# A change to a kernel

A Trainium2 kernel in raw Bass. Each change is traced through the code before it is run; then its result is given, and at the end why.

## The inputs

From the reference program:

~~~python
D_MODEL = 1024
BATCH = 1
SEQ = 512
DEPTH = 2
N_MIXERS = 2
CHUNK = 64
RMS_EPS = 1e-6
RWKV_HEAD = 64
RWKV_HEADS = D_MODEL // RWKV_HEAD
DECAY_LORA = max(32, int(round(1.8 * D_MODEL ** 0.5 / 32)) * 32)
A_LORA = max(32, int(round(1.8 * D_MODEL ** 0.5 / 32)) * 32)
GATE_LORA = max(32, int(round(0.6 * D_MODEL ** 0.8 / 32)) * 32)
GN_EPS = 64e-5
N_SHIFT_MIX = 6
SGU_BLOCK = 128
D_SGU = D_MODEL
SGU_GROUPS = 8
SGU_GROUP_DIM = D_SGU // SGU_GROUPS
LN_EPS = 1e-5
D_FF = -(-8 * D_MODEL // (3 * 256)) * 256
N_A = (DEPTH + 1) // N_MIXERS + (0 if N_MIXERS == 2 else 0)
N_B = DEPTH // N_MIXERS
DEPTH_2 = 1
D_MIX = D_MODEL
MLA_HEADS = 4
MLA_NOPE = 128
MLA_ROPE = 64
MLA_QK = MLA_NOPE + MLA_ROPE
MLA_V = 128
MLA_Q_LORA = 384
MLA_KV_LORA = 256
DIFF_HEADS = 4
DIFF_DQK = 64
DIFF_DV = 2 * DIFF_DQK
IN_MLA = MLA_Q_LORA + MLA_KV_LORA + MLA_ROPE
IN_DIFF_Q = DIFF_HEADS * 2 * DIFF_DQK
IN_DIFF_V = DIFF_HEADS * DIFF_DV
IN_COLS = IN_MLA + 2 * IN_DIFF_Q + IN_DIFF_V
def setup_inputs(seed=0):
    out = dict(first_inputs(seed))
    for name, value in second_inputs(seed + 1).items():
        if name != "x":
            out[name + "_2"] = value
    return out
def setup_inputs(seed=0):
    import zlib
    import numpy as np
    out = dict(_drawn_inputs(seed))
    spreads = {}
    factors = {'rwkv_w1': 2.992,
     'rwkv_w2': 2.965,
     'rwkv_gn_b': 2.947,
     'sgu_b_in': 4.106,
     'sgu_ln_b': 7.747,
     'ada_b_2': 8.0,
     'norm1_g_2': 8.0,
     'mla_q_lat_g_2': 8.0,
     'mla_w_q_up_2': 8.0,
     'mla_kv_lat_g_2': 8.0,
     'mla_w_kv_up_2': 5.291,
     'mla_q_g_2': 8.0,
     'mla_k_g_2': 8.0,
     'diff_q_g_2': 8.0,
     'diff_k_g_2': 8.0,
     'diff_lq1_2': 64.0,
     'diff_lk1_2': 64.0,
     'diff_lq2_2': 8.0,
     'diff_lk2_2': 8.0,
     'diff_subln_g_2': 8.0,
     'norm2_g_2': 8.0,
     'peer_w_q_2': 5.805,
     'peer_sub_keys_2': 5.794,
     'peer_u_2': 6.44,
     'peer_v_2': 5.791}
    for name, (base, spread) in spreads.items():
        noise = np.random.default_rng([zlib.crc32(name.encode()), seed]).standard_normal(out[name].shape)
        drawn = base * np.exp(spread * noise) if base else spread * noise
        out[name] = __import__('jax').numpy.asarray(drawn.astype(out[name].dtype))
    for name, factor in factors.items():
        out[name] = (out[name] * factor).astype(out[name].dtype)
    return out
~~~

## The kernel

This version passes the check below. Parts that the changes do not touch are left out, as marked.

~~~python
from contextlib import ExitStack
import numpy as np
import concourse.bass as bass
# ... lines 4 to 9 stand in the diff
ACT = mybir.ActivationFunctionType
AX = mybir.AxisListType
T = 512
D = 1024
NT = T // 128
KD = D // 128
BASE = 16512
KB = 1024
AT_X, AT_RAW, AT_SPLIT, AT_PHASE, AT_CONST = 0, 16, 32, 56, 194
AHEAD = 2
NJ = 128
E_HALF = float(np.exp(-0.5))
LEVELS = (1, 2, 4, 8, 16, 32, 64)
STRICT, INCL, M1T = 7, 8, 9
VEC1 = (("ng00", 8), ("ng02", 8), ("ng10", 8), ("ng12", 8), ("mix", 48), ("w0", 8), ("a0", 8), ("kk", 8),
        ("ka", 8), ("rk", 8))
VEC2 = (("bin", 8), ("adab", 48), ("n1", 8), ("n2", 8), ("qlat", 3), ("kvlat", 2), ("qg", 1), ("kg", 1),
        ("subln", 1), ("c", 8))
class Events:
    def __init__(self, make):
        self.make, self.sems, self.table = make, {}, None
        self.count, self.values, self.also = {}, {}, {}
    def sem(self, name):
        if name not in self.sems:
            self.sems[name] = self.make(f"s_{len(self.sems)}_" + name.replace(" ", "_"))
        return self.sems[name]
    def up(self, name, *key, by=1):
        self.count[name] = self.values[(name, *key)] = self.count.get(name, 0) + by
        return self.sem(name), by
    def at(self, name, *key):
        if self.table is None:
            return None, 1
        name, *key = self.also.get((name, *key), (name, *key))
        return self.sem(name), self.table[(name, *key)]
    def same(self, event, other):
        self.also[event] = other
    def counted(self):
        self.table, self.count, self.values = self.values, {}, {}
class Waits:
    def __init__(self, eng):
        self.eng, self.met = eng, {}
    def wait_ge(self, sem, value):
        if self.met.get(id(sem), 0) < value:
            self.eng.wait_ge(sem, value)
            self.met[id(sem)] = value
class Dry:
    def __getattr__(self, name):
        return lambda *a, **k: self
class Banks:
    def __init__(self, aps):
        self.aps = aps
        self.start()
    def start(self):
        self.turn, self.by, self.left = list(range(len(self.aps))), {}, [()] * len(self.aps)
    def take(self, key, *left, kept=None):
# ... lines 65 to 70 left out
        before, self.left[i], self.by[key] = self.left[i], left, i
# ... lines 72 to 115 left out
def program(nc, I, out, ctx):
    ev = Events(lambda name: ctx.enter_context(nc.semaphore(name)))
    up, at = ev.up, ev.at
# ... lines 119 to 129 left out
    def pair(name, kb, k):
        return [place(f"{name}{n}", AT_PHASE + kb + 2 * k * h, [128, k, 512], R32)[:, :, :]
                for h, n in enumerate("hl")]
    X = place("x_rows", AT_X, [128, 4, D])[:, :, :]
    raws = [place(f"raw{i}", AT_RAW + 4 * i, [128, 1024])[:, :] for i in range(4)]
    splits = [[place(f"w{n}{i}", AT_SPLIT + 8 * i + 4 * h, [128, 1024], R32)[:, :] for h, n in enumerate("hl")]
              for i in range(3)]
    psum = ctx.enter_context(nc.psum_tensor("bank", [128, 4096], F32))[:, :]
# ... lines 138 to 150 left out
    gb0 = sb("gb0", [128, D])[:, :]
# ... lines 152 to 185 left out
    for i, (n0, n1) in enumerate(((512, 1536), (0, 512), (1536, 2048), (2048, 2240))):
# ... lines 187 to 193 left out
    for c, piece in enumerate(st.pieces):
# ... lines 195 to 250 left out
    def subtracter(dve, on_dve):
        done = [0]
        def rest(upto):
            while done[0] < min(upto, N_PIECES):
# ... lines 255 to 260 left out
                dve.tensor_tensor(lo, raw_of(c), hi.bitcast(F32), ALU.subtract).then_inc(*up("w split", c))
# ... lines 262 to 264 left out
    def tiles_of(kind, groups):
        got = []
        for gi, (g0, gw, _) in enumerate(groups):
            if kind == "F":
                got.append([(gi, q, g0 - groups[0][0] + j, min(128, gw - j)) for q, j in enumerate(range(0, gw, 128))])
# ... lines 270 to 272 left out
    def pe_gemm(pe, on_pe, kind, plan, operand, ready, emptied, beside=None, apart=False):
# ... lines 274 to 276 left out
        for gi, (g0, gw, group) in enumerate(groups):
# ... lines 278 to 282 left out
            for step in steps:
                for (_, q, j, m), (b, before) in zip(tiles, got):
                    for c in step:
# ... lines 286 to 292 left out
                        for k in range(k0, k0 + kn):
# ... lines 294 to 299 left out
                            for n, (a, y) in enumerate(three):
# ... lines 301 to 317 left out
    def evac_gemm(kind, plan, ahead, take, beside=None, later=False):
        groups = st.plans[plan]
        at_piece = 0
        for gi, (_, _, group) in enumerate(groups):
# ... lines 322 to 338 left out
    row_junk = f("row junk", 4, D)
    def act_rows(act, on_act, b, rows, x_ready, take=None):
        def squares(tt):
            for what in x_ready(tt):
                on_act.wait_ge(*at(*what))
            if take and tt:
                on_act.wait_ge(*at("row squares", b, tt - 1))
            act.activation(row_junk if take else rows[:, tt, :], X[:, tt, :], ACT.Square,
                           accum_out=small[:, tt:tt + 1]).then_inc(*up("row squares", b, tt))
        def root(tt):
            c = small[:, tt:tt + 1]
            on_act.wait_ge(*at("row mean", b, tt))
            act.sqrt(c, c).then_inc(*up("act root", "row", b, tt))
# ... lines 352 to 361 left out
    def dve_rows(dve, on_dve, b, o=None, take=None, x_free=()):
        def mean(tt):
            c = small[:, tt:tt + 1]
            on_dve.wait_ge(*at("row squares", b, tt))
            dve.tensor_scalar(c, c, 1.0 / D, 1e-6, ALU.mult, ALU.add).then_inc(*up("row mean", b, tt))
        def scale(tt):
            c = small[:, tt:tt + 1]
            on_dve.wait_ge(*at("act root", "row", b, tt))
            dve.reciprocal(c, c).then_inc(*up("dve step", "row rstd", b, tt))
            on_dve.wait_ge(*at("dve step", "row rstd", b, tt))
            on_dve.wait_ge(*at("constants in"))
            dve.tensor_scalar(diag[:, tt, :], ident, c, None, ALU.mult).then_inc(*up("row scale", b, tt))
# ... lines 374 to 395 left out
    def pe_turn_rows(pe, on_pe, b, emptied):
        got = [banks.take(("rows", b, ft), *emptied(ft)) for ft in range(KD)]
        for tts, fts in ((range(3), range(4)), (range(3), range(4, 8)), ((3,), range(8))):
            for tt in tts:
                on_pe.wait_ge(*at("row scale", b, tt))
# ... lines 401 to 421 left out
    def dve_parts(dve, on_dve, b, dst, gain, shift=None, shifted=None):
        for ft in range(KD + 1):
            if shift is None and ft < KD:
                on_dve.wait_ge(*at("x rounded", "norm", b, ft))
                dve.scalar_tensor_tensor(dst[1][:, ft, :], banks["rows", b, ft], gain(ft),
                                         dst[0][:, ft, :].bitcast(F32), ALU.mult,
                                         ALU.subtract).then_inc(*up("x split", "norm", b, ft))
# ... lines 429 to 434 left out
            if shift is not None and ft:
                on_dve.wait_ge(*at("x rounded", "norm", b, ft - 1))
                to = dst[1][:, ft - 1, :]
                dve.tensor_tensor(to, like(shifted[(ft - 1) % 2], to), dst[0][:, ft - 1, :].bitcast(F32),
                                  ALU.subtract).then_inc(*up("x split", "norm", b, ft - 1))
# ... lines 440 to 452 left out
    def dve_post(dve, on_dve, b, plan, o, o_free):
        def take(gi, q, n0, n):
            for what in o_free:
                on_dve.wait_ge(*at(*what))
            on_dve.wait_ge(*at("gb0 in", b))
            on_dve.wait_ge(*at("post squares", b, gi, q))
            dve.tensor_tensor(o[:, q, n0:n0 + n], banks[plan, gi, q], gb0[:, n0:n0 + n],
# ... lines 460 to 472 left out
    lo_mid = [gb0[:, 0:512], gb0[:, 512:1024]]
# ... lines 474 to 498 left out
    def pe_keys(pe, on_pe, k):
        if k == 0:
            key_bank[:] = banks.take(("keys",), ("act root", "keys"))
            on_pe.wait_ge(*at("tables in", "heads"))
        b, before = key_bank
# ... lines 504 to 532 left out
        b, before = bonus_bank
# ... lines 534 to 536 left out
        for tt in range(NT):
# ... lines 538 to 573 left out
    def dve_sums(dve, on_dve, k):
# ... lines 575 to 584 left out
        dve.tensor_tensor(se[:, k, :], p4[:, :, 127], p4[:, :, 63], ALU.subtract).then_inc(
# ... lines 586 to 647 left out
    def pe_loras(pe, on_pe):
        got = [banks.take(("loras", q), ("lora mid", q)) for q in range(3)]
        for h_piece, xx_piece in zip(st.plans["loras h"][0][2], st.plans["loras xx"][0][2]):
            for c, parts, name in ((h_piece, xs, "h"), (xx_piece, xxs, "xx")):
# ... lines 652 to 654 left out
                for k in range(k0, k0 + kn):
                    on_pe.wait_ge(*at("x split", name, k))
                    x = parts[0][:, k, :], parts[1][:, k, :]
                    for q, ((j, m), (b, before)) in enumerate(zip(LORA_TILES, got)):
# ... lines 659 to 661 left out
                        for n, (a, y) in enumerate(((hi, x[0]), (hi, x[1]), (lo, x[0]))):
# ... lines 663 to 670 left out
        for gi, (_, _, (c,)) in enumerate(st.plans["wa2"]):
# ... lines 672 to 675 left out
            for q in range(4):
                for n, rows in enumerate((slice(0, 64), slice(64, 128))):
# ... lines 678 to 687 left out
    def dve_parts_of(dve, on_dve, name, k):
        src, dst = (h, xs) if name == "h" else (xx, xxs)
        on_dve.wait_ge(*at("x rounded", name, k))
        dve.tensor_tensor(dst[1][:, k, :], src[:, k, :], dst[0][:, k, :].bitcast(F32),
                          ALU.subtract).then_inc(*up("x split", name, k))
    def pool_scales(pool, on_pool):
        on_pool.wait_ge(*at("constants in"))
        for c in st.plans["loras xx"][0][2]:
            k0, kn = st.pieces[c][3:5]
            on_pool.wait_ge(*at(f"w in {c % 4}", c))
            for i, (a, b) in zip(LORA_MIX, LORA_COLUMNS):
                m = vecs("mix", 48)[:, 8 * i + k0:8 * i + k0 + kn]
                t = pool.tensor_tensor(raw_of(c)[:, :, a:b], raw_of(c)[:, :, a:b],
                                       m.unsqueeze(2).to_broadcast([128, kn, b - a]), ALU.mult)
# ... lines 702 to 717 left out
    def act_project(act, on_act, cast):
# ... lines 719 to 733 left out
        for q, (rows, how, to) in enumerate(((slice(0, 64), ACT.Tanh, wa_mid), (slice(0, 128), ACT.Sigmoid, lo_mid[0]),
# ... lines 735 to 783 left out
    def dve_mix_rest(dve, on_dve, i, k):
        on_dve.wait_ge(*at("x rounded", "mix", i, k))
        dve.tensor_tensor(xs[1][:, k, :], mt[k % 2], xs[0][:, k, :].bitcast(F32),
                          ALU.subtract).then_inc(*up("x split", "mix", i, k))
    def dve_project(dve, on_dve, rest):
# ... lines 789 to 793 left out
        for k in range(KD + 1):
            if k < KD:
                on_dve.wait_ge(*at("h", k))
                dve.tensor_tensor(xx[:, k, 1:T], h[:, k, 0:T - 1], h[:, k, 1:T], ALU.subtract)
# ... lines 798 to 840 left out
    first_set = [{n: f(f"{n}{q}", kb + 2 * i, 512).rearrange("p (h x) -> p h x", h=4) for i, n in enumerate(NAMES)}
                 for q, kb in enumerate((32, 48))]
# ... lines 843 to 851 left out
    id4 = ident.unsqueeze(1).to_broadcast([128, 4, 128])
    DECAYED = [("decays dve", KD - 1, "all"), ("decays act", KD - 1, 3)]
    def mk(i, n=4):
        return masks[:, i, :].unsqueeze(1).to_broadcast([128, n, 128])
# ... lines 856 to 867 left out
    def pe_scan(pe, on_pe):
        for what in DECAYED:
            on_pe.wait_ge(*at(*what))
        def grid(g, name, q):
# ... lines 872 to 876 left out
            for i, pf in enumerate(pairs(g)):
# ... lines 878 to 902 left out
        for g in range(NG):
# ... lines 904 to 914 left out
            for li in range(1, 7):
                for u, (q, hv) in enumerate(UNITS):
# ... lines 917 to 925 left out
                for u, (q, hv) in enumerate(UNITS):
# ... lines 927 to 947 left out
            for i, pf in enumerate(pairs(g)):
# ... lines 949 to 967 left out
            for i, pf in enumerate(pairs(g)):
# ... lines 969 to 979 left out
            for i, pf in enumerate(pairs(g)):
# ... lines 981 to 992 left out
            if ch < 3:
# ... lines 994 to 998 left out
                for i, pf in enumerate(pairs(g)):
# ... lines 1000 to 1010 left out
    def act_scan(act, on_act):
        on_act.wait_ge(*at("tables in", "heads"))
# ... lines 1013 to 1035 left out
        for g in range(NG):
# ... lines 1037 to 1043 left out
            for li in range(1, 7):
                for u, (q, hv) in enumerate(UNITS):
# ... lines 1046 to 1070 left out
    def dve_scan(dve, on_dve):
        on_dve.wait_ge(*at("tables in", "heads"))
# ... lines 1073 to 1121 left out
        def centre(g):
# ... lines 1123 to 1127 left out
            dve.tensor_tensor(c8, c8, mu.unsqueeze(2).to_broadcast([128, 8, 64]),
                              ALU.subtract).then_inc(*step(g, "centred"))
        def scale(g):
# ... lines 1131 to 1137 left out
            dve.tensor_tensor(c8, c8, va.unsqueeze(2).to_broadcast([128, 8, 64]),
                              ALU.mult).then_inc(*step(g, "scaled"))
        first(0)
        for g in range(NG):
# ... lines 1142 to 1149 left out
            for li in range(1, 7):
                for u, (q, hv) in enumerate(UNITS):
# ... lines 1152 to 1163 left out
            if ch < 3:
                bb = banks["s", g].rearrange("p (h x) -> p h x", h=4)
                on_dve.wait_ge(*at("state full", g))
                for q in range(2):
                    pr = slice(64 * q, 64 * q + 64)
                    t = dve.tensor_tensor(ST[pr, 4 * gp:4 * gp + 4, pr], bb[pr, :, pr],
                                          se[pr, 4 * gp:4 * gp + 4, ch].unsqueeze(2).to_broadcast([64, 4, 64]),
# ... lines 1171 to 1181 left out
    def dve_gn(eng, on, up_, done, g, chain):
# ... lines 1183 to 1188 left out
        eng.tensor_tensor(v8, v8, bonus[:, ch, 8 * gp:8 * gp + 8].unsqueeze(2).to_broadcast([128, 8, 64]), ALU.mult)
        on.wait_ge(*at("dve step", "y", g, "scaled"))
        on.wait_ge(*at("gn in"))
        eng.tensor_tensor(Yc, Yc, gb0[:, gc], ALU.mult).then_inc(*up_(chain, "gn", g, 0))
# ... lines 1193 to 1196 left out
    def pool_scan(pool, on_pool):
        on_pool.wait_ge(*at("tables in", "heads"))
# ... lines 1199 to 1224 left out
    def dve_gated(dve, on_dve, rest):
        on_dve.wait_ge(*at("y full", NG - 1))
        rest(st.plans["wo"][0][2][0] + AHEAD)
        for ft in range(KD + 1):
# ... lines 1229 to 1234 left out
            if ft:
                on_dve.wait_ge(*at("x rounded", "gated", ft - 1))
                dve.tensor_tensor(yF[1][:, ft - 1, :], gy[(ft - 1) % 2], yF[0][:, ft - 1, :].bitcast(F32),
                                  ALU.subtract).then_inc(*up("x split", "gated", ft - 1))
# ... lines 1239 to 1279 left out
    def dve_ffn(dve, on_dve, i, rest, o_prev, x_free=()):
# ... lines 1281 to 1284 left out
        def split(j):
            on_dve.wait_ge(*at("x rounded", "ffn", i, j))
            dve.tensor_tensor(a2[1][:, j, :], ffn_tmp[j % 8], a2[0][:, j, :].bitcast(F32),
                              ALU.subtract).then_inc(*up("x split", "ffn", i, j))
# ... lines 1289 to 1291 left out
                on_dve.wait_ge(*at("tile full", ("up", i, g), gi, q))
                on_dve.wait_ge(*at("gate silu", i, j))
                dve.tensor_tensor(ffn_tmp[j % 8], ffn_tmp[j % 8], banks[("up", i, g), gi, q],
                                  ALU.mult).then_inc(*up("ffn prod", i, j))
# ... lines 1296 to 1313 left out
    def sp_sgu(sp, on_sp):
# ... lines 1315 to 1320 left out
        sp.dma_start(gb0, I["sgu_ln_w"][0].partition_broadcast(128)).then_inc(*up("sgu in", by=16))
# ... lines 1322 to 1379 left out
    def dve_sgu(dve, on_dve, rest):
# ... lines 1381 to 1398 left out
        def centre(tt):
            dve.tensor_scalar(sgu_v[:, tt, :], sgu_v[:, tt, :], mv[:, tt, 0:1], small[:, 4 + tt:5 + tt],
                              ALU.subtract, ALU.mult).then_inc(*up("sgu rows", tt))
# ... lines 1402 to 1429 left out
        def split(g):
            on_dve.wait_ge(*at("x rounded", "sgu", g))
            dve.tensor_tensor(sgu_us[1][:, g, :], sgu_u[:, g, :], sgu_us[0][:, g, :].bitcast(F32),
                              ALU.subtract).then_inc(*up("x split", "sgu", g))
        for g in range(8):
# ... lines 1435 to 1437 left out
            dve.tensor_tensor(btmp[g % 2].rearrange("p (t i) -> p t i", t=4),
                              banks["sgu s", g].rearrange("p (t i) -> p t i", t=4),
                              bsb[:, g * 128:(g + 1) * 128].unsqueeze(1).to_broadcast([128, 4, 128]),
# ... lines 1441 to 1449 left out
    def pool_sgu(pool, on_pool):
        on_pool.wait_ge(*at("sgu in"))
        for tt in range(NT):
            on_pool.wait_ge(*at("sgu rows", tt))
            pool.tensor_tensor(sgu_v[:, tt, :], sgu_v[:, tt, :], gb0, ALU.mult).then_inc(*up("pool step", "sgu", tt))
# ... lines 1455 to 1475 left out
    ptm = [f("p", 83, 512), f("p", 85, 512), f("p", 28, 512), f("p", 30, 512), gb0[:, 0:512], gb0[:, 512:1024]]
# ... lines 1477 to 1501 left out
    def bc(v, n, m):
        return v.unsqueeze(2).to_broadcast([128, n, m])
    def rope(eng, on, x, n, tt, r, gain, tmp, chain, key):
        c1 = cosr[:, tt].unsqueeze(1).to_broadcast([128, n, 32])
        s1 = sinr[:, tt].unsqueeze(1).to_broadcast([128, n, 32])
# ... lines 1507 to 1511 left out
        eng.tensor_tensor(x, x, gain.unsqueeze(1).to_broadcast([128, n, 64]),
# ... lines 1513 to 1519 left out
        eng.tensor_tensor(x1, x1, ta_, ALU.subtract)
# ... lines 1521 to 1569 left out
    def pe_gate_rows(pe, on_pe, b_, col, ready):
        on_pe.wait_ge(*at(*ready))
        for hf in range(2):
# ... lines 1573 to 1575 left out
            for i in range(4):
                k = hf * 4 + i
                t = pe.matmul(b[:, i * 128:(i + 1) * 128], mod[:, col + k:col + k + 1].to_broadcast([128, 128]),
# ... lines 1579 to 1585 left out
    def pe_turn(pe, on_pe, key, sources, full, *left, kept=None):
        b, before = banks.take(key, *left, kept=kept)
        for what in before:
            on_pe.wait_ge(*at(*what))
        for i, x in enumerate(sources):
            t = pe.transpose(b[0:x.shape[1], i * 128:(i + 1) * 128], x, ident)
        t.then_inc(*up(*full))
    def pe_attn(pe, on_pe):
# ... lines 1594 to 1624 left out
        for step in range(36):
            if step == 15:
                turn_mla()
            for u, phase in phases(step):
                qt, hh = AT_UNITS[u]
                n = (qt + 1) * 128
                if phase == "soft":
# ... lines 1632 to 1641 left out
                    for i, two_ in zip(soft_ids(u), terms):
# ... lines 1643 to 1645 left out
                        for x, (l_, r__) in enumerate(two_):
# ... lines 1647 to 1737 left out
        for step in range(36):
# ... lines 1739 to 1785 left out
    def dve_attn(dve, on_dve, rest):
# ... lines 1787 to 1790 left out
        for i in range(4):
            evac_gemm("T", ("in", i), rest, copier(1, dve.tensor_copy, on_dve, ("in", i), pj[:, :, IN_AT[i]:2240]),
                      rope_beside(dve_rope_diff, dve, on_dve, ("in", i)) if i % 2 else None)
            if i == 1:
# ... lines 1795 to 1801 left out
                for tt in range(NT):
                    for n, cs in enumerate((slice(0, 384), slice(384, 640))):
# ... lines 1804 to 1806 left out
        for ft in range(5):
            on_dve.wait_ge(*at("x rounded", "lat", ft))
            dve.scalar_tensor_tensor(lat2[1][:, ft, :], banks["lat", ft],
                                     vec("qlat", ft) if ft < 3 else vec("kvlat", ft - 3),
                                     lat2[0][:, ft, :].bitcast(F32), ALU.mult,
                                     ALU.subtract).then_inc(*up("x split", "lat", ft))
# ... lines 1813 to 1821 left out
        dve.tensor_tensor(ls[:, 2:3], ls[:, 1:2], ls[:, 0:1], ALU.subtract).then_inc(*up("dve step", "lam", "diff"))
# ... lines 1823 to 1844 left out
        for step in range(36):
# ... lines 1846 to 1906 left out
        on_dve.wait_ge(*at("dve step", "subln", "rstd"))
        for u in range(16):
            qt, hh = AT_UNITS[u]
            mo = mixed_[:, qt, 512 + hh * 128:640 + hh * 128]
            on_dve.wait_ge(*at("att out", u))
            t = dve.tensor_scalar(mo, mo, ss[:, u:u + 1], 0.8, ALU.mult, ALU.mult)
        t.then_inc(*up("att subln"))
        rest(st.plans["attn out"][0][2][0] + AHEAD)
        for ft in range(8):
            on_dve.wait_ge(*at("x rounded", "attno", ft))
            dve.scalar_tensor_tensor(mF[1][:, ft, :], banks["attno", ft], vec("subln", 0) if ft >= 4 else 1.0,
                                     mF[0][:, ft, :].bitcast(F32), ALU.mult,
                                     ALU.subtract).then_inc(*up("x split", "attno", ft))
        dve_gate_rows(dve, on_dve, 5, gb0)
        def take_x(gi, q, n0, n):
            on_dve.wait_ge(*at("tile full", "attn out", gi, q))
            on_dve.wait_ge(*at("gate rows", 5, 1))
            dve.tensor_tensor(at_tmp[:, q, n0:n0 + n], banks["attn out", gi, q], gb0[:, n0:n0 + n],
                              ALU.mult).then_inc(*up("x gate", gi, q))
            on_dve.wait_ge(*at("x gate", gi, q))
            dve.tensor_tensor(X[:, q, n0:n0 + n], X[:, q, n0:n0 + n], at_tmp[:, q, n0:n0 + n],
                              ALU.add).then_inc(*up("x gated", gi, q))
        evac_gemm("T", "attn out", rest, take_x)
    def pool_attn(pool, on_pool):
        on_pool.wait_ge(*at("dve step", "mla", "rstd"))
        for tt in range(NT):
            q4, _, _, _ = mla_parts(tt)
            kp = pj[:, tt, 640:704].rearrange("p (s n) -> p s n", s=1)
            pool.tensor_tensor(q4[:, :, 0:128], q4[:, :, 0:128], bc(rs[:, tt, 0:4], 4, 128), ALU.mult)
            rope(pool, on_pool, q4[:, :, 128:192], 4, tt, rs[:, tt, 4:8], gm, wm[:, 1536:2048], "pool step",
                 ("rope", tt, 0))
            rope(pool, on_pool, kp, 1, tt, rs[:, tt, 12:13], gmk, wm[:, 2048:2560], "pool step", ("rope", tt, 1))
    peer_t = [place(f"peerh{n}", AT_PHASE + 16 * h, [128, 4, 8, 128], R32)[:, :, :, :] for h, n in enumerate("hl")]
    peer_h, peer_rows = [x.rearrange("p t k n -> p k t n") for x in peer_t], fT("peer_rows", 32)
    qT = f("peer_q", 32, 8192).rearrange("p (t s n) -> p t s n", t=4, s=16)
    qF = qT.rearrange("p t s n -> p s t n")
    y_row = f("y_row", 0, 1024)
    taken = [f("taken", kb, 1024) for kb in (16, 32, 36, 40, 44, 0, 48, 52)]
    H_BANK, PLACES = (6, 7), 5
    h_row = psum[:, 3072:4096]
    ident_r = place("ident_r", at_gb0 + 0.5625, [128, 128], R32)[:, :]
    pkn = f("pkn", 64, 2048).rearrange("p (s d) -> p s d", s=16)
    kT = f("pkT", 72, 2048).rearrange("p (s n) -> p s n", s=16)
    A5 = f("route", 80, 4096)
    sc = A5[:, 0:2048].rearrange("p (s n) -> p s n", s=16)
    at_5 = [2048]
    def piece(n):
        at_5[0] += n
        return A5[:, at_5[0] - n:at_5[0]]
    tv, ti, tif = piece(256), piece(256), piece(256)
    fv, fp = piece(128), piece(128)
    fa, fb = piece(128), piece(128)
    gt_, ii, jj = piece(128), piece(128), piece(128)
    sw, mz = piece(128), piece(16)
    cand = f("cand", 64, 2048)
# ... lines 1962 to 1969 stand in the diff
    Gd = nc.dram_tensor("coefs", [12, 128, 128 * 32], F32, kind="Internal").ap()
    Ad = nc.dram_tensor("acts", [NJ, 128, TD], F32, kind="Internal").ap()
    Vd = I["peer_v_2"][0].rearrange("(i j) d -> i j d", j=128)
    Eu = [place(f"eu{q}", AT_RAW + 4 * q, [128, 1024])[:, :] for q in range(2)]
    Et = [[place(f"et{n}{q}", AT_RAW + 8 + 8 * q + 4 * h, [128, 1024], R32)[:, :] for h, n in enumerate("hl")]
          for q in range(3)]
    Eg = [place(f"eg{q}", AT_RAW + 32 + 2 * q, [128, TD])[:, :] for q in range(2)]
    Vs = [[place(f"vs{n}{q}", AT_PHASE + 48 + 8 * q + 4 * h, [128, 1024], R32)[:, :] for h, n in enumerate("hl")]
          for q in range(4)]
    Gb = [f("gd", 80 + 12 * q, 3072) for q in range(2)]
    at_v = AT_PHASE + 104
    gl = [place(f"gl{q}", at_v + 1.5 * q, [128, TD])[:, :] for q in range(5)]
    Cb = [[place(f"coef{n}{q}", at_v + 7.5 + 3 * q + 1.5 * h, [128, TD], R32)[:, :] for h, n in enumerate("hl")]
          for q in range(4)]
    Vb = [place(f"vb{q}", at_v + 19.5 + 4 * q, [128, 1024])[:, :] for q in range(3)]
    y_tmp = [f("y", 4, 512), f("y", 6, 512)]
    SCORES_AT, EXP_AT, TURN_AT, PAIRS_AT = (0, 2, 16, 56), (8, 28, 65, 103), (0, 34, 71, 105), (0, 36, 74, 106)
    PER_TURN, LEAD = 17, 4
    DOTS_BY = ((8, 0), (16, 4), (28, 15), (36, 23), (53, 45), (65, 56), (74, 64), (91, 86), (103, 97), (123, 119))
    def dots_by(j):
        for (j0, n0), (j1, n1) in zip(DOTS_BY, DOTS_BY[1:]):
            if j0 <= j < j1:
                return n0 + (n1 - n0) * (j - j0) // (j1 - j0)
        return -LEAD if j < DOTS_BY[0][0] else DOTS_BY[-1][1]
    def turn_units(units, tt, m):
        units.until(PAIRS_AT[tt] + (m + 1) * PER_TURN // 32)
    def ring(n):
        many = 8 if n < 120 else 5
        if n < 8:
            return n, None
        for last in range(n - 1, -1, -1):
            if ring_at[last] == n % many:
                return n % many, last
    ring_at, ring_last = {}, {}
    for n in range(256):
        ring_at[n], ring_last[n] = ring(n)
    SCORED_AT, SEARCHED_AT, PAIRED_AT = (4, 8, 12), (6, 10, 14), 12
    def sp_u(sp, on_sp, j):
        if j < 2:
            on_sp.wait_ge(*at("w split", max(c for c in range(N_PIECES) if c % 4 == j)))
        else:
            on_sp.wait_ge(*at("u split", j - 2))
        sp.dma_start(Eu[j % 2], I["peer_u_2"][j]).then_inc(*up(f"u in {j % 2}", j, by=16))
    def act_u(act, on_act, j):
        on_act.wait_ge(*at(f"u in {j % 2}", j))
        if j >= 3:
            on_act.wait_ge(*at("act full", j - 3))
        else:
            on_act.wait_ge(*at("w split", N_PIECES - 1))
        act.copy(Et[j % 3][0], Eu[j % 2]).then_inc(*up("u rounded", j))
    def pool_u(pool, on_pool, j):
        on_pool.wait_ge(*at("u rounded", j))
        pool.tensor_tensor(Et[j % 3][1], Eu[j % 2], Et[j % 3][0].bitcast(F32),
                           ALU.subtract).then_inc(*up("u split", j))
    def pe_activate(pe, on_pe, j):
        tb = Et[j % 3]
        b, before = banks.take(("act", j), ("gelu", j))
# ... lines 2027 to 2030 left out
        for k in range(KD):
            for i, (un, hn) in enumerate(((0, 0), (0, 1), (1, 0))):
# ... lines 2033 to 2043 left out
    def pool_take(pool, on_pool, n):
# ... lines 2045 to 2049 left out
        if ring_last[n] is not None:
            on_pool.wait_ge(*at("row used", ring_last[n]))
        table = I["u_rows"] if n < 128 else I["peer_v_2"][0]
        pool.indirect_dma_start(taken[ring_at[n]], None, table, bass.IndirectOffsetOnAxis(
            ap=pick[:, n % 128:n % 128 + 1], axis=0)).then_inc(*up(f"row in {ring_at[n]}", n, by=16))
    def dve_dot(dve, on_dve, n):
        on_dve.wait_ge(*at(f"row in {ring_at[n]}", n))
        on_dve.wait_ge(*at("bank full", "h row", 1))
        dve.scalar_tensor_tensor(taken[ring_at[n]], taken[ring_at[n]], 1.0, h_row, ALU.mult, ALU.mult,
                                 accum_out=a_first[:, n:n + 1]).then_inc(*up("row used", n))
    def dve_sum(dve, on_dve, n):
        on_dve.wait_ge(*at(f"row in {ring_at[128 + n]}", 128 + n))
        if n == 0:
            on_dve.wait_ge(*at("dve step", "first weights"))
            on_dve.wait_ge(*at("row used", 127))
            dve.tensor_scalar(y_row, taken[ring_at[128 + n]], a_first[:, 0:1], None, ALU.mult).then_inc(
                *up("row used", 128))
        else:
            on_dve.wait_ge(*at("row used", 127 + n))
            dve.scalar_tensor_tensor(y_row, taken[ring_at[128 + n]], a_first[:, n:n + 1], y_row, ALU.mult,
                                     ALU.add).then_inc(*up("row used", 128 + n))
# ... lines 2071 to 2099 left out
            act_gelu(act, on_act, j)
        return Units(one)
    def sp_keys(sp, on_sp):
        on_sp.wait_ge(*at("x gated", 1, 3))
        sp.dma_start(pkn, I["peer_sub_keys_2"][0].rearrange("h s n d -> n (h s) d")).then_inc(*up("keys in", by=16))
        sp.dma_start(iot, I["k_iota"].partition_broadcast(128)).then_inc(*up("tables in", "iota", by=16))
    def sp_route(sp, on_sp, units):
        sp_u(sp, on_sp, 0)
        sp_u(sp, on_sp, 1)
        for tt in range(1, NT):
            for part in range(4):
                turn_units(units, tt, 8 * part + 7)
                units()
                on_sp.wait_ge(*at("staged", tt, part, 28))
                sp.dma_start(Gd[tt * 4 - 4 + part], stage[part % 2].rearrange("p j t -> p (j t)")).then_inc(
                    *up(f"coefs out {part % 2}", tt, part, by=16))
    def pe_route(pe, on_pe, units):
        def scores_of(tt, g):
            b, before = banks.take(("scores", tt, g), ("scores", tt, g))
            for what in before:
                on_pe.wait_ge(*at(*what))
            on_pe.wait_ge(*at(*copied("pkT", g)))
            for i in range(4):
                s = g * 4 + i
                on_pe.wait_ge(*at(*copied("peer q", s)))
                t = pe.matmul(b[:, i * 128:(i + 1) * 128], qT[:, tt, s, :], kT[:, s, :], start=True, stop=True)
            t.then_inc(*up("bank full", "scores", tt, g))
        def first_scores(p):
            if p in SCORED_AT:
                scores_of(0, SCORED_AT.index(p))
        pe_turn_rows(pe, on_pe, 5, lambda ft: [("norm shifted", 5, ft)])
        on_pe.wait_ge(*at("keys in"))
        for g in range(4):
            pe_turn(pe, on_pe, ("pkT", g), [pkn[:, g * 4 + i, :] for i in range(4)], ("bank full", "pkT", g),
                    copied("pkT", g))
        pe_gemm(pe, on_pe, "F", "peer q", lambda k: (peer_h[0][:, k, :], peer_h[1][:, k, :]),
                lambda k: ("x split", "norm", 5, k), lambda gi, q: [copied("peer q", 4 * gi + q)], first_scores)
        scores_of(0, 3)
        pe_gate_rows(pe, on_pe, 6, 40, ("ada done", "n2"))
        on_pe.wait_ge(*at("dve step", "ident rounded"))
        for half in range(2):
            b, before = banks.take(("h row", half), kept=H_BANK[half])
            for what in before:
                on_pe.wait_ge(*at(*what))
            for i in range(4):
                for n in range(2):
                    t = pe.matmul(b[:, i * 128:(i + 1) * 128], peer_t[n][:, 0, half * 4 + i, :], ident_r, start=n == 0,
                                  stop=n == 1)
            t.then_inc(*up("bank full", "h row", half))
        def scores(tt):
            for g in range(4):
                scores_of(tt, g)
        def pairs(tt):
            for m in range(32):
                b, before = banks.take(("g", tt, m), ("staged", tt, m // 8, m % 8 * 4))
# ... lines 2155 to 2166 stand in the diff
        scores(1)
        units.until(SCORES_AT[2])
        scores(2)
        for tt in range(1, NT):
            units.until(TURN_AT[tt])
            on_pe.wait_ge(*at("dve step", "route", tt, "weights"))
            pe_turn(pe, on_pe, ("ijg", tt), (ii, jj, gt_), ("bank full", "ijg", tt), ("onehot", 32 * tt - 1),
                    kept=PLACES)
            pairs(tt)
            if tt == 1:
                units.until(SCORES_AT[3])
                scores(3)
    def act_route(act, on_act, cast, units):
        act_rows(act, on_act, 5, peer_rows, lambda tt: [("x gated", 1, tt)])
        cast(st.plans["peer q"][0][2][0] + AHEAD)
        act_parts(act, on_act, 5, peer_h, None, shifted)
        def take_q(gi, q, n0, n):
            if q % 2 == 0:
                on_act.wait_ge(*at("tile full", "peer q", gi, q))
                act.copy(qF[:, 4 * gi + q, :, :], like(banks["peer q", gi, q], qF[:, 0, :, :])).then_inc(
                    *up("copied act", "peer q", 4 * gi + q))
        def scores_of(tt, g):
            on_act.wait_ge(*at("bank full", "scores", tt, g))
            if tt:
                on_act.wait_ge(*at("top", tt - 1, "s", 12, 4, 3))
            act.copy(sc[:, g * 4:g * 4 + 4, :], banks["scores", tt, g].rearrange("p (a b) -> p a b", a=4)).then_inc(
                *up("scores", tt, g))
        def first_scores(p):
            if p - 1 in SCORED_AT:
                scores_of(0, SCORED_AT.index(p - 1))
        for g in range(0, 4, 2):
            on_act.wait_ge(*at("bank full", "pkT", g))
            act.copy(kT[:, g * 4:g * 4 + 4, :], banks["pkT", g].rearrange("p (a b) -> p a b", a=4)).then_inc(
                *up("copied act", "pkT", g))
        evac_gemm("F", "peer q", cast, take_q, first_scores)
        scores_of(0, 3)
        act_u(act, on_act, 0)
        act_u(act, on_act, 1)
        def scores(tt):
            units.until(SCORES_AT[tt])
            for g in range(4):
                scores_of(tt, g)
        def exp(tt):
            units.until(EXP_AT[tt])
            on_act.wait_ge(*at("dve step", "route", tt, "less top"))
            act.activation(sw, sw, ACT.Exp).then_inc(*up("route exp", tt))
        def staged(tt):
            for m in range(32):
                part, q = m // 8, m % 8 * 4
                on_act.wait_ge(*at("pairs full", 32 * tt - 32 + m))
                n = 4 * tt - 4 + part
                if n >= 2:
                    on_act.wait_ge(*at(f"coefs out {part % 2}", 1 + (n - 2) // 4, (n - 2) % 4))
                act.copy(stage[part % 2][:, :, q:q + 4].rearrange("p j t -> p t j"),
                         banks["g", tt, m].rearrange("p (t j) -> p t j", t=4)).then_inc(*up("staged", tt, part, q))
# ... lines 2222 to 2225 left out
        for tt in range(1, NT):
# ... lines 2227 to 2231 left out
    def dve_route(dve, on_dve, rest, dots):
# ... lines 2233 to 2245 left out
        def top16(rows, *key):
            for step in range(5):
                if step in ((2, 4) if key[1] == "c" else (2,)):
                    dots()
                for i, (x, v, at_) in enumerate(rows):
# ... lines 2251 to 2267 left out
        fpu, au, bu = fp.bitcast(U32), fa.bitcast(U32), fb.bitcast(U32)
        fv3, sw3, g3 = [x.rearrange("p (h k) -> p h k", h=8) for x in (fv, sw, gt_)]
        def largest(tt, s0):
            on_dve.wait_ge(*at("scores", tt, s0 // 4))
            top16([(sc[:, s, :], tv[:, s * 16:s * 16 + 16], ti[:, s * 16:s * 16 + 16])
                   for s in range(s0, s0 + 4)], tt, "s", s0)
            dots()
        def best_pairs(tt, h0):
            on_dve.wait_ge(*at("top", tt, "s", 4 + 2 * h0, 4, 3))
            dve.tensor_tensor(cand4[:, h0:h0 + 4], s4[:, h0:h0 + 4, 0, :].unsqueeze(3).to_broadcast([128, 4, 16, 16]),
                              s4[:, h0:h0 + 4, 1, :].unsqueeze(2).to_broadcast([128, 4, 16, 16]), ALU.add).then_inc(
                                  *up("dve step", "route", tt, ("sums", h0)))
            on_dve.wait_ge(*at("dve step", "route", tt, ("sums", h0)))
            top16([(cand[:, h_ * 256:(h_ + 1) * 256], fv[:, h_ * 16:h_ * 16 + 16], fp[:, h_ * 16:h_ * 16 + 16])
                   for h_ in range(h0, h0 + 4)], tt, "c", h0)
        def experts(tt, did, have):
            on_dve.wait_ge(*at("top", tt, "s", 12, 4, 3))
            dve.tensor_copy(tif, ti.bitcast(U32)).then_inc(*did("places"))
            for h0 in (0, 4)[0 if tt else 1:]:
                best_pairs(tt, h0)
                dots()
            on_dve.wait_ge(*at("top", tt, "c", 4, 4, 3))
            dve.tensor_single_scalar(au, fpu, 4, ALU.logical_shift_right)
            dve.tensor_single_scalar(bu, fpu, 15, ALU.bitwise_and).then_inc(*did("which"))
            on_dve.wait_ge(*have("which"))
            dve.tensor_copy(fa, au)
            dve.tensor_copy(fb, bu).then_inc(*did("as floats"))
            on_dve.wait_ge(*have("as floats"))
            on_dve.wait_ge(*at("tables in", "iota"))
            for src, half, dst in ((fa, 0, ii), (fb, 1, jj)):
                places = src.rearrange("p (h k) -> p h k", h=8).unsqueeze(3).to_broadcast([128, 8, 16, 16])
                dve.tensor_tensor(cand4, places, iob.unsqueeze(1).unsqueeze(1).to_broadcast([128, 8, 16, 16]),
                                  ALU.is_equal).then_inc(*did(("equal", half)))
                on_dve.wait_ge(*have(("equal", half)))
                dve.tensor_tensor(cand4, cand4, f4[:, :, half, :].unsqueeze(2).to_broadcast([128, 8, 16, 16]),
                                  ALU.mult).then_inc(*did(("picked", half)))
                dots()
                on_dve.wait_ge(*have(("picked", half)))
                dve.tensor_reduce(dst, cand.rearrange("p (k a) -> p k a", a=16), AX.X,
                                  ALU.add).then_inc(*did(("index", half)))
                dots()
                on_dve.wait_ge(*have(("index", half)))
            if tt == 0:
                dve.scalar_tensor_tensor(jj, ii, 128.0, jj, ALU.mult, ALU.add).then_inc(*did("expert"))
                on_dve.wait_ge(*have("expert"))
                dve.tensor_copy(pick, jj).then_inc(*up("dve step", "picked first"))
            dve.tensor_tensor(sw3, fv3, fv3[:, :, 0:1].to_broadcast([128, 8, 16]),
                              ALU.subtract).then_inc(*did("less top"))
        def weights(tt, dst, did, have):
            on_dve.wait_ge(*at("route exp", tt))
            dve.tensor_reduce(mz[:, 0:8], sw3, AX.X, ALU.add).then_inc(*did("sum"))
            on_dve.wait_ge(*have("sum"))
            dve.reciprocal(mz[:, 0:8], mz[:, 0:8]).then_inc(*did("one over"))
            on_dve.wait_ge(*have("one over"))
            dve.tensor_tensor(dst.rearrange("p (h k) -> p h k", h=8), sw3,
# ... lines 2323 to 2339 stand in the diff
            if p in SEARCHED_AT:
                largest(0, 4 * SEARCHED_AT.index(p))
# ... lines 2342 to 2347 stand in the diff
        for tt in range(NT):
            def did(step):
                return up("dve step", "route", tt, step)
            def have(step):
                return at("dve step", "route", tt, step)
            experts(tt, did, have)
            if tt + 1 < NT:
                largest(tt + 1, 0)
                largest(tt + 1, 4)
            if tt == 0:
                dots.known = True
            weights(tt, gt_ if tt else g_first, did, have)
            if tt + 1 < NT:
                largest(tt + 1, 8)
                largest(tt + 1, 12)
            if tt:
                pairs(tt, did, have)
    ROUTED = [("pairs full", 95), ("row used", 119), ("staged", 3, 3, 28), ("coefs out 0", 3, 2), ("coefs out 1", 3, 3)]
    V_AHEAD, SUMS_AT = 4, 8
    def sp_experts(sp, on_sp, units):
        def load(j):
            if j % 8 == 0:
                if j >= 16:
                    on_sp.wait_ge(*at("coef prod", j - 9))
                sp.dma_start(Gb[j // 8 % 2].rearrange("p (h x) -> p h x", h=12),
                             Gd.rearrange("h i x -> i h x")[:, :, 32 * j:32 * j + 256]).then_inc(
                                 *up(f"coefs in {j // 8 % 2}", j // 8, by=16))
            if j >= 3:
                on_sp.wait_ge(*at("v split", j - 3))
            sp.dma_start(Vb[j % 3], Vd[:, j, :]).then_inc(*up(f"v in {j % 3}", j, by=16))
            on_sp.wait_ge(*at(f"act out {j % 2}", j))
            if j >= 5:
                on_sp.wait_ge(*at("coef split", j - 5))
            sp.dma_start(gl[j % 5], Ad[j]).then_inc(*up(f"acts in {j % 5}", j, by=16))
        units.until(NJ - V_AHEAD)
        for what in ROUTED:
            on_sp.wait_ge(*at(*what))
        for j in range(V_AHEAD - 1):
            load(j)
            units()
        units.until(NJ)
        sp_store(sp, on_sp, NJ - 1)
        for j in range(V_AHEAD - 1, NJ):
            load(j)
    def pe_experts(pe, on_pe, units):
        units.until(NJ)
        banks.back(PLACES)
        ys = {}
        for tt in range(1, NT):
            for n in range(2):
                ys[tt, n] = banks.take(("y", tt, n))
        def add(j, tt, n, last):
            b, before = ys[tt, n]
            if j == 0:
                for what in before:
# ... lines 2403 to 2405 left out
            for i, (cn, vn) in enumerate(((0, 0), (0, 1), (1, 0))):
# ... lines 2407 to 2414 left out
        for tt in range(1, NT):
# ... lines 2416 to 2418 left out
    def act_experts(act, on_act, units):
# ... lines 2420 to 2433 left out
        for j in range(V_AHEAD - 1, NJ):
            parts(j)
            if j == SUMS_AT - 2:
                on_act.wait_ge(*at("row used", 127))
                act.activation(a_first, a_first, ACT.Gelu).then_inc(*up("first gelu"))
    def dve_experts(dve, on_dve, dots):
# ... lines 2440 to 2445 left out
        def v_rest(j):
            on_dve.wait_ge(*at("v rounded", j))
            dve.tensor_tensor(Vs[j % 4][1], Vb[j % 3], Vs[j % 4][0].bitcast(F32),
                              ALU.subtract).then_inc(*up("v split", j))
# ... lines 2450 to 2454 left out
        for j in range(NJ):
# ... lines 2456 to 2458 left out
            dve.tensor_tensor(Cb[j % 4][1], gl[j % 5], Cb[j % 4][0].bitcast(F32),
                              ALU.subtract).then_inc(*up("coef split", j))
# ... lines 2461 to 2473 left out
        on_dve.wait_ge(*at("row used", 255))
# ... lines 2475 to 2477 left out
        for tt in range(1, NT):
# ... lines 2479 to 2498 left out
    def gain(sp, on_sp, b, vector, *free):
        for what in free:
            on_sp.wait_ge(*at(*what))
        sp.dma_start(gb0, vector.partition_broadcast(128)).then_inc(*up("gb0 in", b, by=16))
    def sp_program(sp):
        on_sp = Waits(sp)
        fetch = fetcher(sp, on_sp)
        for tt in range(NT):
# ... lines 2507 to 2510 left out
        for dst, src in ((heads, "k_heads"), (vec2, "k_vec2"), (bones, "k_bones"),
                         (masks.rearrange("p a b -> p (a b)"), "k_masks")):
            sp.dma_start(dst, I[src]).then_inc(*up("tables in", "heads", by=16))
        fetch(st.plans["ada", 0][0][2][0])
        on_sp.wait_ge(*at("tile full", "g2", 1, 3))
        sp.dma_start(gb0, I["rwkv_gn_w"][0].partition_broadcast(128)).then_inc(
# ... lines 2517 to 2541 left out
        for tt in range(NT):
# ... lines 2543 to 2573 left out
        on_dve = Waits(dve)
# ... lines 2575 to 2613 left out
def constants(inputs):
# ... lines 2615 to 2617 left out
    for n, m in enumerate(LEVELS):
# ... lines 2619 to 2671 left out
~~~

## The check

Each version is built for the chip and then run in the instruction-level simulator with its race detector on. The run must end, and the outputs must be finite and agree with the reference within bounds. A version can fail by a data race, a semaphore race, a deadlock, NaN or inf, wrong values, a read of memory that it has not written, or a refusal by the build. The simulator fills memory that was never written with NaN and refuses most reads of bytes that still belong to an earlier tile.

## Change 1, to the kernel above

~~~diff
--- before.py
+++ after.py
@@ -4,6 +4,7 @@
 from concourse import mybir
 F32 = mybir.dt.float32
 R32 = mybir.dt.float32r
+B16 = mybir.dt.bfloat16
 U8 = mybir.dt.uint8
 U32 = mybir.dt.uint32
 ALU = mybir.AluOpType
@@ -1962,8 +1963,11 @@
     iot, iob = gb0[:, 0:128], gb0[:, 0:16]
     trs = [banks.aps[PLACES][:, i * 128:i * 128 + 128] for i in range(3)]
     stage = [f("stage", 96 + 16 * i, 4096).rearrange("p (j t) -> p j t", j=128) for i in range(2)]
-    onehots = [[x[:, 512 * h:512 * h + 512].rearrange("p (t n) -> p t n", t=4) for h in range(2)]
+    onehots = [[x.bitcast(B16)[:, 512 * h:512 * h + 512].rearrange("p (n t) -> p n t", t=4) for h in range(4)]
                for x in (f("oh", 128, 1024), f("oh", 132, 1024), place("onehot2", AT_RAW + 36, [128, 1024])[:, :])]
+    iota4 = gb0[:, 128:384].bitcast(B16).rearrange("p (n t) -> p n t", t=4)
+    i_b, j_b = [ii.bitcast(B16)[:, 128 * h:128 * h + 128] for h in range(2)]
+    thirds = [jj.bitcast(B16)[:, 0:128], jj.bitcast(B16)[:, 128:256], gt_.bitcast(B16)[:, 0:128]]
     pick = gb0[:, 528:656].bitcast(U32)
     g_first, a_first = gb0[:, 656:784], gb0[:, 784:912]
     TD = T - 128
@@ -2155,12 +2159,13 @@
                 for what in before:
                     on_pe.wait_ge(*at(*what))
                 n = 32 * tt - 32 + m
-                oi, oj = onehots[n % 3]
+                oi, *weighted = onehots[n % 3]
                 if m == 0:
                     units.until(PAIRS_AT[tt])
                 on_pe.wait_ge(*at("onehot", n))
                 for x in range(4):
-                    t = pe.matmul(b[:, x * 128:(x + 1) * 128], oi[:, x, :], oj[:, x, :], start=True, stop=True)
+                    for k, ow in enumerate(weighted):
+                        t = pe.matmul(b[:, x * 128:(x + 1) * 128], oi[:, :, x], ow[:, :, x], start=k == 0, stop=k == 2)
                 t.then_inc(*up("pairs full", n))
                 turn_units(units, tt, m)
         units.until(SCORES_AT[1])
@@ -2323,17 +2328,31 @@
                               mz[:, 0:8].unsqueeze(2).to_broadcast([128, 8, 16]), ALU.mult).then_inc(*did("weights"))
         def pairs(tt, did, have):
             on_dve.wait_ge(*at("bank full", "ijg", tt))
+            dve.tensor_copy(i_b, trs[0])
+            dve.tensor_copy(j_b, trs[1])
+            dve.tensor_copy(thirds[0], trs[2]).then_inc(*did("third 0"))
+            on_dve.wait_ge(*have("third 0"))
+            dve.tensor_tensor(fa, trs[2], thirds[0], ALU.subtract).then_inc(*did("less third 0"))
+            on_dve.wait_ge(*have("less third 0"))
+            dve.tensor_copy(thirds[1], fa).then_inc(*did("third 1"))
+            on_dve.wait_ge(*have("third 1"))
+            dve.tensor_tensor(fb, fa, thirds[1], ALU.subtract).then_inc(*did("less third 1"))
+            on_dve.wait_ge(*have("less third 1"))
+            dve.tensor_copy(thirds[2], fb).then_inc(*did("third 2"))
+            on_dve.wait_ge(*have("third 2"))
             for m in range(32):
                 n = 32 * tt - 32 + m
                 if n >= 3:
                     on_dve.wait_ge(*at("pairs full", n - 3))
-                oi, oj = onehots[n % 3]
-                i4, j4, w4 = [x[:, 4 * m:4 * m + 4].unsqueeze(2).to_broadcast([128, 4, 128]) for x in trs]
-                dve.tensor_tensor(oj, iot.unsqueeze(1).to_broadcast([128, 4, 128]), j4,
-                                  ALU.is_equal).then_inc(*did(("places", m)))
-                dve.tensor_tensor(oi, iot.unsqueeze(1).to_broadcast([128, 4, 128]), i4, ALU.is_equal)
+                oi, *weighted = onehots[n % 3]
+                i4, j4, *w4 = [x[:, 4 * m:4 * m + 4].unsqueeze(1).to_broadcast([128, 128, 4])
+                               for x in (i_b, j_b, *thirds)]
+                dve.tensor_tensor(weighted[2], iota4, j4, ALU.is_equal).then_inc(*did(("places", m)))
+                dve.tensor_tensor(oi, iota4, i4, ALU.is_equal)
                 on_dve.wait_ge(*have(("places", m)))
-                dve.tensor_tensor(oj, oj, w4, ALU.mult).then_inc(*up("onehot", n))
+                for k in range(3):
+                    t = dve.tensor_tensor(weighted[k], weighted[2], w4[k], ALU.mult)
+                t.then_inc(*up("onehot", n))
                 if m % 3 < 2:
                     dots()
         def first_search(p):
@@ -2342,6 +2361,8 @@
             if p == PAIRED_AT:
                 best_pairs(0, 0)
         dve.tensor_copy(ident_r, ident).then_inc(*up("dve step", "ident rounded"))
+        on_dve.wait_ge(*at("tables in", "iota"))
+        dve.tensor_copy(iota4, iot.unsqueeze(2).to_broadcast([128, 128, 4]))
         evac_gemm("F", "peer q", rest, take_q, first_search)
         largest(0, 12)
         dve_gate_rows(dve, on_dve, 6, gb1)
~~~

### Trace

1. The hunks in order.
 - `B16` names bfloat16.
 - `onehots` becomes three buffers of four bf16 `[128,128,4]` views. `iota4` is `gb0[:, 128:384]` viewed as bf16. `i_b`/`j_b` lie in `ii`. `thirds` lie in `jj` and in `gt_`.
 - `pe_route.pairs`: three accumulating matmuls per 128-column slice of the `("g", tt, m)` bank.
 - `dve_route.pairs`: copies out of `trs`, a three-way bf16 split of the weights through `fa` and `fb`, new one-hot builds, and new "dve step" keys.
 - `dve_route` start: a wait on `("tables in", "iota")` and a copy into `iota4`, after the `ident_r` copy.

2. Sizes of the one-hots. `f("oh", 128, 1024)` has 1024 fp32, which is 2048 bf16. With h = 0..3 the slices are 0:512, 512:1024, 1024:1536 and 1536:2048, each rearranged to n = 128, t = 4. The last ends exactly at the buffer's end, and the bytes are those already held before.

3. Is the strided matmul legal? `oi[:, :, x]` has partition dim 128 and one free dim of 128 at step 4 bf16 elements, with element-aligned starts at x = 0..3. Both operands are bf16 and the output is the fp32 slice `b[:, x*128:(x+1)*128]`. That closes within the operand rules.

4. Do three-matmul groups in one bank disturb each other? For x = 0, k = 0 starts, k = 1 adds, k = 2 adds; then x = 1 starts. The Trainium skill's PSUM page says a start clears the written bits of the whole bank but not its data. Slice 0 is already finished when slice 1 starts, so nothing adds to it afterwards. After x = 3, `t` is the last matmul and carries "pairs full"; matmuls complete in program order. Closed.

5. The split. `trs[0..2]` hold the transposes of `ii`, `jj`, `gt_`, and DVE waits for `("bank full", "ijg", tt)`, so PE has finished reading all three before `i_b`, `j_b` and `thirds` overwrite them. Indices up to 127 are exact in bf16. Third 0 is waited for before the subtraction, each following step waits for its producer, and waiting for "third 0" covers the earlier `i_b` and `j_b` copies on the same in-order queue. Each instruction has at most one PSUM tensor input. `fa` and `fb` are free by then, since the index comparisons that read them came earlier in `experts`. Next trip, tt+1: `experts` rewrites `ii` and `jj` only after `pairs(tt)` on the same queue.

6. The one-hot loop. For m = 0, tt = 1: n = 0, buffer 0. `weighted[2]` gets the equality for j, `oi` that for i, then the wait on `("places", 0)`. k = 0 and k = 1 read `weighted[2]`, and k = 2 rewrites it in place last, so the 0/1 pattern survives until its final use. At n = 3, "pairs full" 0 is waited for before buffer 0 is reused. At n = 95 (tt = 3, m = 31), buffer 2 waits on pair 92. "onehot" sits on the last product. Closed.

7. Who writes `iota4`, and when? `on_dve.wait_ge(*at("tables in", "iota"))` precedes the copy. `sp_keys` issues that DMA after `("x gated", 1, 3)`, an earlier DVE increment, so no cycle appears. The source is `iot = gb0[:, 0:128]`, disjoint from columns 128:384. 512 bf16 fill 256 fp32 exactly. The copy has no increment, but many later DVE waits precede its first reader in `pairs(1)`.

8. What else lives in `gb0[:, 128:384]`? `pick` is 528:656, `g_first` 656:784, `a_first` 784:912, all clear. `ident_r = place("ident_r", at_gb0 + 0.5625, [128, 128], R32)` also lies there. `place` offsets are in KiB (`AT_RAW + 4 * i` per 1024 fp32), so 0.5625 KiB is 576 bytes, or fp32 column 144. The view covers columns 144 to 272, just past `iot`. `iota4` covers 128 to 384, so all of `ident_r` lies inside it. The definition of `at_gb0` is not printed; its name and the packing around 0:128 and 528 make it the start of `gb0`.

9. Is `ident_r` dead when `iota4` is written? DVE runs `dve.tensor_copy(ident_r, ident).then_inc(*up("dve step", "ident rounded"))` and at once `dve.tensor_copy(iota4, ...)`. PE reads `ident_r` in the "h row" matmuls, after `on_pe.wait_ge(*at("dve step", "ident rounded"))`. Those come after the whole "peer q" gemm and `scores_of(0, 3)`. Nothing rewrites `ident_r` in between on any printed line. So it is live.

10. Is it a race or an ordered overwrite? ACT's `take_q` copies only even q, so odd q falls to DVE through `evac_gemm("F", "peer q", rest, take_q, ...)`, issued after the `iota4` copy. PE's `scores_of(0, 3)` waits on `copied("peer q", s)` for s = 12..15, odd ones included, before the "h row" matmuls. A later DVE increment on an in-order queue puts the `iota4` write before PE's read. The DVE `take_q` body is left out, but the even/odd split is plain. The overwrite is thus ordered and certain.

11. What PE then multiplies by. Column 144 of `gb0` is bf16 element 32 of `iota4`, n = 8; column 271 ends in n = 71. Each fp32 word is two equal bf16 integers, a finite number close to 8..71, the same in every partition. `h_row` becomes, per column, about that integer times a sum over tokens instead of the row of h. `dve_dot` multiplies gathered rows by `h_row` into `a_first`, which goes through Gelu and weights the sums for the first 128 tokens. All finite, all wrong.

12. Ranking. Steps 2 to 7 close. The overlap in steps 8 to 11 occurs on every schedule, orders itself through the "peer q" copies, and raises no NaN. A race report on the overwrite is the lesser possibility. The forecast is finite but wrong values in the first token block.

Verdict before the run: it gives wrong values (chance of passing: 5 in 100).

### Result

The version failed with a data race.

~~~text
RaceCondition: Single-core race (core 0)
WRITE(gb0_65) without proper synchronization with prior op WRITE(ident_r_193) which is DVE instruction #1747, but this WRITE is only synchronized with DVE instructions through #1742.
Prior Instruction I-25832 : DVE TensorCopy out=[dt.float32r@ident_r_193_set:[[128, 128], [1, 128]]] in=[dt.float32@ident_60_set:[[128, 128], [1, 128]]]  update:S[s_56_dve_step]++1
Current Instruction I-25834 : DVE TensorCopy wait:S[s_128_tables_in]>=80 out=[dt.bfloat16@gb0_65_set+256:[[2048, 128], [1, 512]]] in=[dt.float32@gb0_65_set:[[1024, 128], [1, 128], [0, 4]]] 
~~~

## Trying a fix

Steps 8 and 9 found it: WRITE(gb0_65) at +256 bf16 is `iota4` from column 128, and `ident_r_193` covers 144 to 272. The prior write is #1747; the current one is synchronized only through #1742. A wait would still destroy live `ident_r`, so `iota4` needs 256 other columns: 272:528, before `pick`.

~~~diff
--- before.py
+++ after.py
@@ -1966,5 +1966,5 @@
     onehots = [[x.bitcast(B16)[:, 512 * h:512 * h + 512].rearrange("p (n t) -> p n t", t=4) for h in range(4)]
                for x in (f("oh", 128, 1024), f("oh", 132, 1024), place("onehot2", AT_RAW + 36, [128, 1024])[:, :])]
-    iota4 = gb0[:, 128:384].bitcast(B16).rearrange("p (n t) -> p n t", t=4)
+    iota4 = gb0[:, 272:528].bitcast(B16).rearrange("p (n t) -> p n t", t=4)
     i_b, j_b = [ii.bitcast(B16)[:, 128 * h:128 * h + 128] for h in range(2)]
     thirds = [jj.bitcast(B16)[:, 0:128], jj.bitcast(B16)[:, 128:256], gt_.bitcast(B16)[:, 0:128]]
~~~

Columns 272 to 528 hold exactly 256 fp32 words, or 512 bf16 elements. They begin where `ident_r` ends and stop where `pick` begins, so both writes keep their own bytes and need no order. The main risk is a left-out user of those columns. A second is the in-place product into `weighted[2]`, which follows two reads of it with no wait between; queue order probably suffices there. A pass is more likely than not. Chance of passing: 77 in 100.

The patched version passed the check.

The run confirms that 272:528 suits `iota4`: no left-out user of those columns was caught, though only left-out lines could have ruled one out, and the unwaited in-place product into `weighted[2]` drew no report. The patched version was not run on a chip. The patch cures the fault: it separates the bytes, adds no wait and keeps the whole change. That `ident_r` ends at column 272 rests on `at_gb0`, whose definition is not printed; the pass agrees with it. The try's "so `iota4` needs 256 other columns" goes too far. A wait on `("dve step", "ident rounded")` alone would still destroy `ident_r`, but by the printed lines the copy could also stand later, after a wait on `("bank full", "h row", 1)` and before `pairs(1)`.

## Why change 1 failed

By the checker's message, queue order alone does not order two Vector engine writes to the same bytes: the later one needs a wait or an explicit drain that covers the earlier. The wait in front of the `iota4` copy, on "tables in", counts DMAs and says nothing of that earlier write. Before the change no `iota4` lay over `ident_r`, and `iot` ended short of it.

A chip would be harmed too, by the code: PE's "h row" matmuls still need `ident_r`, and whichever write lands last in the shared bytes destroys the other's data. The Trainium skill's Vector engine page measures stale data for a same-engine read-after-write; this pair is a write after a write.

The trace in hindsight. Steps 8 and 9 found the shared bytes, and step 9 even noted that the second copy follows the first "at once". Step 10 then went wrong. It asked only whether the `iota4` write precedes PE's read, and concluded "The overwrite is thus ordered and certain". The pair write against write was never tested; for those two writes, issue order on DVE was taken to be enough.

Elsewhere the kernel waits for its own DVE step, as after `("dve step", "row rstd", b, tt)`; between these two copies it does not. Step 12 repeated the error, saying that the overlap "orders itself", and ranked the race as the lesser possibility, though the race is what the checker reported.

Step 11 is also wrong in one detail. In `peer_t` the partitions are features, as its use as the contracted operand of "peer q" shows, so the sum would run over a block of features, not over tokens. The wrong values it predicts are likely, but no run reached them.

To carry over. When a change adds a view inside a shared buffer such as `gb0`, list every other placement over those bytes and check write against write as well as write against read. Under this checker, the later of two Vector engine writes to overlapping bytes needs a wait that covers the earlier one, or an explicit drain between them, even when it directly follows; a wait on something else does not count. Where the earlier data is still live, that wait is not enough: give the views separate bytes, or hold the later write until the last read is done.
